# A change to a kernel

A Trainium2 kernel in Tile. Each change is traced through the code before it is run; then its result is given, and at the end why.

## The inputs

From the reference program:

~~~python
D_MODEL = 1024
BATCH = 1
SEQ = 1024
DEPTH = 1
HEAD_DIM = 64
D_MIX = 2 * D_MODEL
A_HEADS = D_MIX // 4 // HEAD_DIM
A_WIDTH = A_HEADS * HEAD_DIM
A_PATTERNS = ((128, 1), (512, 4), (2048, 16))
B_WIDTH = D_MIX // 2
B_HEADS = B_WIDTH // HEAD_DIM
B_GROUPS = 2
B_STATE = 128
B_CONV = 4
B_CHUNK = 128
C_HEADS = D_MIX // 4 // HEAD_DIM
C_KV_HEADS = 2
C_REP = C_HEADS // C_KV_HEADS
C_WIDTH = C_HEADS * HEAD_DIM
C_KV_WIDTH = C_KV_HEADS * HEAD_DIM
C_WINDOW = 128
BAND_BLOCK = 128
NORM_EPS = 1e-6
A_COLS = 4 * A_WIDTH
B_CONV_CH = B_WIDTH + 2 * B_GROUPS * B_STATE
B_COLS = B_WIDTH + B_CONV_CH + B_HEADS
C_COLS = 2 * C_WIDTH + 2 * C_KV_WIDTH
IN_COLS = A_COLS + B_COLS + C_COLS
kernel_name = "hymba_dilated_ssd_sinkswa_trunk"
_drawn_inputs = setup_inputs
def setup_inputs(seed: int = 0) -> dict:
    key = jax.random.key(seed)
    ks = jax.random.split(key, 16)
    f32 = jnp.float32
    x = jax.random.normal(ks[0], (BATCH, SEQ, D_MODEL), f32)
    c = jax.random.normal(ks[1], (BATCH, D_MODEL), f32)
    ada_w = jax.random.normal(ks[2], (DEPTH, D_MODEL, 3 * D_MODEL), f32) * (0.5 * D_MODEL ** -0.5)
    ada_b = jax.random.normal(ks[3], (DEPTH, 3 * D_MODEL), f32) * 0.02
    pre_norm_w = 1.0 + 0.02 * jax.random.normal(ks[4], (DEPTH, D_MODEL), f32)
    post_norm_w = 1.0 + 0.02 * jax.random.normal(ks[5], (DEPTH, D_MODEL), f32)
    w_in = jax.random.normal(ks[6], (DEPTH, D_MODEL, IN_COLS), f32) * D_MODEL ** -0.5
    conv_w = jax.random.normal(ks[7], (DEPTH, B_CONV, B_CONV_CH), f32) * B_CONV ** -0.5
    conv_b = 0.02 * jax.random.normal(ks[8], (DEPTH, B_CONV_CH), f32)
    dt0 = jnp.exp(jax.random.uniform(ks[9], (DEPTH, B_HEADS), f32,
                                     math.log(1e-3), math.log(1e-1)))
    dt_bias = dt0 + jnp.log(-jnp.expm1(-dt0))
    a_log = jnp.log(jax.random.uniform(ks[10], (DEPTH, B_HEADS), f32, 1.0, 16.0))
    d_skip = 1.0 + 0.02 * jax.random.normal(ks[11], (DEPTH, B_HEADS), f32)
    ssm_norm_w = 1.0 + 0.02 * jax.random.normal(ks[12], (DEPTH, B_WIDTH), f32)
    sinks = 0.5 * jax.random.normal(ks[13], (DEPTH, C_HEADS), f32)
    w_out = jax.random.normal(ks[14], (DEPTH, D_MIX, D_MODEL), f32) * D_MIX ** -0.5
    return {"x": x, "c": c, "ada_w": ada_w, "ada_b": ada_b, "pre_norm_w": pre_norm_w,
            "post_norm_w": post_norm_w, "w_in": w_in, "conv_w": conv_w, "conv_b": conv_b,
            "dt_bias": dt_bias, "a_log": a_log, "d_skip": d_skip, "ssm_norm_w": ssm_norm_w,
            "sinks": sinks, "w_out": w_out}
def setup_inputs(seed=0):
    import zlib
    import numpy as np
    out = dict(_drawn_inputs(seed))
    spreads = {}
    factors = {'pre_norm_w': 6.903,
     'post_norm_w': 22.452,
     'conv_b': 64.0,
     'd_skip': 200.0,
     'ssm_norm_w': 200.0,
     'sinks': 200.0}
    for name, (base, spread) in spreads.items():
        noise = np.random.default_rng([zlib.crc32(name.encode()), seed]).standard_normal(out[name].shape)
        drawn = base * np.exp(spread * noise) if base else spread * noise
        out[name] = __import__('jax').numpy.asarray(drawn.astype(out[name].dtype))
    for name, factor in factors.items():
        out[name] = (out[name] * factor).astype(out[name].dtype)
    return out
~~~

## The kernel

This version passes the check below. Parts that the changes do not touch are left out, as marked.

~~~python
import math
from contextlib import ExitStack
import numpy as np
import concourse.bass as bass
import concourse.tile as tile
from concourse import bacc, bass_isa, mybir
from concourse.bass_utils import run_bass_kernel_spmd
from concourse.masks import make_identity
from concourse._compat import with_exitstack
F32 = mybir.dt.float32
F32R = mybir.dt.float32r
AF = mybir.ActivationFunctionType
ALU = mybir.AluOpType
PSUM = bass.MemoryType.PSUM
DRAM = bass.MemoryType.DRAM
P = 128
SEQ = 1024
DM = 1024
NT = SEQ // P
KT = DM // P
IN_COLS = 5904
QA, KA, VA, ZA = 0, 512, 1024, 1536
ZB, XS, BB, CB, DT = 2048, 3072, 4096, 4352, 4608
# ... lines 24 to 45 stand in the diff
    return ap.bitcast(F32)
@with_exitstack
def trunk_kernel(ctx: ExitStack, tc, x, c, ada_w, ada_b, pre_w, post_w, w_in, conv_w, conv_b,
                 dt_bias, a_log, d_skip, ssm_w, sinks, w_out, consts, out):
    nc = tc.nc
    pe, act, dve, pool = nc.tensor, nc.scalar, nc.vector, nc.gpsimd
    const = ctx.enter_context(tc.tile_pool(name="const", bufs=1))
    dram = ctx.enter_context(tc.tile_pool(name="dram", bufs=1, space=DRAM))
    pp = ctx.enter_context(tc.tile_pool(name="pp", bufs=4, space=PSUM))
    pa = ctx.enter_context(tc.tile_pool(name="pa", bufs=2, space=PSUM))
    def bank(tag="s"):
        if tag == "pp":
            t = pp.tile([P, 512], F32, tag="pp", name="pp")
        else:
            t = pa.tile([P, 512], F32, tag=tag, name="pa_" + tag)
        return t
    ident = const.tile([P, P], F32, name="ident")
    make_identity(nc, ident)
    ones = const.tile([P, P], F32, name="ones")
    dve.memset(ones, 1.0)
    zeros = const.tile([P, P], F32, name="zeros")
    dve.memset(zeros, 0.0)
# ... lines 68 to 75 stand in the diff
    h_lo = [hpool.tile([P, SEQ], F32R, name=f"h_lo{i}") for i in range(KT)]
    wpool_cm = tc.tile_pool(name="wpool", bufs=2)
    wpool = wpool_cm.__enter__()
    w_in_v = w_in[0].rearrange("(kt p) n -> p kt n", p=P)
    def load_w(col0, n):
        raw = wpool.tile([P, KT, P], F32, tag="w_raw", name="w_raw")
        hi = wpool.tile([P, KT, P], F32R, tag="w_hi", name="w_hi", bufs=3)
        lo = wpool.tile([P, KT, P], F32R, tag="w_lo", name="w_lo", bufs=3)
        nc.sync.dma_start(raw[:, :, :n], w_in_v[:, :, col0:col0 + n])
        act.copy(hi[:, :, :n], raw[:, :, :n])
        dve.tensor_tensor(lo[:, :, :n], raw[:, :, :n], f32(hi[:, :, :n]), op=ALU.subtract)
        return hi, lo
    def proj_step(ps, hi, lo, kt):
        for i, (w, h) in enumerate(((hi, h_hi), (hi, h_lo), (lo, h_hi))):
            for b in range(2):
                pe.matmul(ps[b], w[:, kt, :], h[kt][:, b * 512:(b + 1) * 512],
                          start=(kt == 0 and i == 0), stop=(kt == KT - 1 and i == 2))
    def proj_t(col0):
        hi, lo = load_w(col0, P)
        ps = [bank("pp"), bank("pp")]
# ... lines 96 to 102 stand in the diff
            raw = wpool.tile([P, 3, 328], F32, tag="w_raw", name="wn_raw")
            o = 0
            for c0, m in pieces:
                nc.sync.dma_start(raw[:, :nk, o:o + m], w_in_v[:, k0:k0 + nk, c0:c0 + m])
                o += m
            hi = wpool.tile([P, 3, 328], F32R, tag="w_hi", name="wn_hi", bufs=3)
            act.copy(hi[:, :nk], raw[:, :nk])
            lo = wpool.tile([P, 3, 328], F32R, tag="w_lo", name="wn_lo", bufs=3)
            dve.tensor_tensor(lo[:, :nk], raw[:, :nk], f32(hi[:, :nk]), op=ALU.subtract)
            tiles.append((hi, lo))
        for tt in range(NT):
            ps = bank("pp")
            ts_ = slice(tt * P, (tt + 1) * P)
# ... lines 116 to 128 stand in the diff
    st = st_cm.__enter__()
    rows1 = st.tile([40, P], F32, name="rows1")
    nc.scalar.dma_start(rows1[0:8, :], c.rearrange("o (t p) -> (o t) p", p=P))
    nc.scalar.dma_start(rows1[8:16, :], pre_w.rearrange("o (t p) -> (o t) p", p=P))
    nc.scalar.dma_start(rows1[16:40, :], ada_b.rearrange("o (t p) -> (o t) p", p=P))
    x_v = x[0].rearrange("(tt p) d -> p tt d", p=P)
    x_sb = st.tile([P, NT, DM], F32, name="x_sb")
    for tt in range(NT):
        nc.sync.dma_start(x_sb[:, tt, :], x_v[:, tt, :])
    ps_c = bank()
    pe.transpose(ps_c[:, :40], rows1, ident[:40, :40])
    cols1 = const.tile([P, 40], F32, name="cols1")
    act.copy(cols1, ps_c[:, :40])
    c_th = st.tile([P, 8], F32, name="c_th")
    act.activation(c_th, cols1[:, 0:8], AF.Tanh, scale=0.5)
    dve.tensor_scalar(c_th, c_th, 1.0, 0.5, op0=ALU.add, op1=ALU.mult)
    c_act = const.tile([P, 8], F32, name="c_act")
# ... lines 146 to 148 left out
    scale_b1 = const.tile([P, 8], F32, name="scale_b1")
    dve.tensor_scalar(scale_b1, cols1[:, 24:32], 1.0, None, op0=ALU.add)
    ssq = st.tile([P, NT], F32, name="ssq")
    rstd = st.tile([P, NT], F32, name="rstd")
    for tt in range(NT):
        sq_junk = st.tile([P, DM], F32, tag="sq_junk", name="sq_junk")
        act.activation(sq_junk, x_sb[:, tt, :], AF.Square, accum_out=ssq[:, tt:tt + 1])
        pool.tensor_scalar(rstd[:, tt:tt + 1], ssq[:, tt:tt + 1], 1.0 / DM, EPS, op0=ALU.mult, op1=ALU.add)
        pool.tensor_tensor(rstd[:, tt:tt + 1], rstd[:, tt:tt + 1], mhalf, op=ALU.pow)
        dve.tensor_scalar(x_sb[:, tt, :], x_sb[:, tt, :], rstd[:, tt:tt + 1], None, op0=ALU.mult)
    ada_v = ada_w[0].rearrange("(kt p) n -> p kt n", p=P)
    first_w = [load_w(BB, P), load_w(CB, P)]
    first_ps = [[bank("pp"), bank("pp")] for _ in range(2)]
    for j in range(KT):
# ... lines 163 to 165 left out
        acc = st.tile([P, 2 * P], F32, tag="ada_acc", name="ada_acc", bufs=2)
        dve.tensor_scalar(acc, ada_t[:, 0], c_act[:, 0:1], None, op0=ALU.mult)
# ... lines 168 to 176 left out
        for b in range(2):
            ps_t = bank()
            for i in range(4):
                pe.transpose(ps_t[:, i * P:(i + 1) * P], x_sb[:, b * 4 + i, j * P:(j + 1) * P], ident)
            hs = slice(b * 512, (b + 1) * 512)
            act.activation(h_hi[j][:, hs], ps_t, AF.Identity, bias=sc[:, 0:1], scale=sc[:, 1:2])
            h_f = st.tile([P, 512], F32, tag="h_f", name="h_f", bufs=2)
            dve.tensor_scalar(h_f, ps_t, sc[:, 1:2], sc[:, 0:1], op0=ALU.mult, op1=ALU.add)
            dve.tensor_tensor(h_lo[j][:, hs], h_f, f32(h_hi[j][:, hs]), op=ALU.subtract)
        for (hi, lo), ps in zip(first_w, first_ps):
            proj_step(ps, hi, lo, j)
    st_cm.__exit__(None, None, None)
    bp_cm = tc.tile_pool(name="bpool", bufs=2)
    bp = bp_cm.__enter__()
    rows2 = bp.tile([68, P], F32, name="rows2", tag="rows2", bufs=1)
# ... lines 192 to 194 left out
    dsk = bp.tile([8, 2], F32, name="dsk", tag="dsk", bufs=1)
    nc.scalar.dma_start(dsk, d_skip.rearrange("o (t h) -> (o t) h", h=2))
    rows3 = bp.tile([8, P], F32, name="rows3", tag="rows3", bufs=1)
    dve.tensor_scalar(rows3.rearrange("t (h p) -> t h p", h=2), fap(dsk, 0, [[1, 2], [0, 64]]), 0.5, None,
                      op0=ALU.mult)
    ps_c = bank()
    pe.transpose(ps_c[:, 0:68], rows2, ident[:68, :68])
    pe.transpose(ps_c[:, 128:136], rows3, ident[:8, :8])
    cols2 = const.tile([P, 68], F32, name="cols2")
    act.copy(cols2, ps_c[:, 0:68])
    d_c = const.tile([P, 8], F32, name="d_c")
    act.copy(d_c, ps_c[:, 128:136])
    ssm_c = const.tile([P, 8], F32, name="ssm_c")
    dve.tensor_scalar(ssm_c, cols2[:, 60:68], 0.5, None, op0=ALU.mult)
    dtb = const.tile([P, 16], F32, name="dtb")
    nc.scalar.dma_start(dtb, row_bcast(dt_bias, 16))
    aneg = const.tile([P, 16], F32, name="aneg")
    nc.scalar.dma_start(aneg, row_bcast(a_log, 16))
    act.activation(aneg, aneg, AF.Exp)
    dve.tensor_scalar(aneg, aneg, -1.0, None, op0=ALU.mult)
    eps_c = const.tile([P, 1], F32, name="eps_c")
# ... lines 216 to 222 stand in the diff
            act.copy(raw[:, 3 + b * 512:3 + (b + 1) * 512], ps[b])
            act.activation(acc[:, hs], ps[b], AF.Identity, bias=cols2[:, 48 + ct:49 + ct],
                           scale=cols2[:, 36 + ct:37 + ct])
        for k in (2, 1, 0):
            dve.scalar_tensor_tensor(acc, raw[:, k:k + SEQ], cols2[:, 12 * k + ct:12 * k + ct + 1], acc,
                                     op0=ALU.mult, op1=ALU.add)
        th = raw[:, 3:3 + SEQ]
        act.activation(th, acc, AF.Tanh, scale=0.5)
        dve.scalar_tensor_tensor(dst, th, 1.0, acc, op0=ALU.add, op1=ALU.mult)
    def gate_tile(pool_, tag, bufs, col0):
        ps = proj_t(col0)
        g = pool_.tile([P, SEQ], F32, tag=tag, name=tag, bufs=bufs)
        for b in range(2):
            hs = slice(b * 512, (b + 1) * 512)
            act.activation(g[:, hs], ps[b], AF.Tanh, scale=0.5)
            dve.scalar_tensor_tensor(g[:, hs], g[:, hs], 1.0, ps[b], op0=ALU.add, op1=ALU.mult)
        return g
    def conv_group(g, first=None):
        bt = bp.tile([P, SEQ], F32, tag="bc", name="bt", bufs=3)
        conv_tile(first[0] if first else proj_t(BB + g * P), 8 + g, bt)
        ct = bp.tile([P, SEQ], F32, tag="bc", name="ct", bufs=3)
        conv_tile(first[1] if first else proj_t(CB + g * P), 10 + g, ct)
        xs = []
        for i in range(4):
            xt = bp.tile([P, SEQ], F32, tag="xs", name="xs", bufs=5)
            conv_tile(proj_t(XS + (4 * g + i) * P), 4 * g + i, xt)
            xs.append(xt)
# ... lines 250 to 258 stand in the diff
    dve.tensor_tensor(dt, dt, fap(dtb, 0, [[0, NT], [1, 16]]), op=ALU.add)
    sp_u = small("sp_u")
    dve.scalar_tensor_tensor(sp_u, dt, -1.0, dt, op0=ALU.mult, op1=ALU.max)
    act.activation(sp_u, sp_u, AF.Exp, scale=-1.0)
    sp_z = small("sp_z")
    dve.tensor_scalar(sp_z, sp_u, 2.0, None, op0=ALU.add)
    dve.reciprocal(sp_z, sp_z)
# ... lines 266 to 268 left out
    dve.tensor_scalar(sp_u, sp_q, 2.0 / 15.0, 2.0 / 13.0, op0=ALU.mult, op1=ALU.add)
    for n in (11, 9, 7, 5, 3, 1):
        dve.tensor_tensor(sp_u, sp_u, sp_q, op=ALU.mult)
        dve.tensor_scalar(sp_u, sp_u, 2.0 / n, None, op0=ALU.add)
    dve.tensor_tensor(sp_u, sp_u, sp_z, op=ALU.mult)
    dve.scalar_tensor_tensor(dt, dt, 0.0, sp_u, op0=ALU.max, op1=ALU.add)
    dta = small("dta")
    dve.tensor_tensor(dta, dt, fap(aneg, 0, [[0, NT], [1, 16]]), op=ALU.mult)
    dta_f = dta.rearrange("p t h -> p (t h)")
    acum = const.tile([P, NT, 16], F32, name="acum")
    acum_f = acum.rearrange("p t h -> p (t h)")
    ps_a = bank()
    pe.matmul(ps_a[:, 0:P], tri, dta_f, start=True, stop=True)
    act.copy(acum_f, ps_a[:, 0:P])
    ps_a2 = bank("o")
    pe.matmul(ps_a2[:, 0:P], ones, dta_f, start=True, stop=True)
    cd = const.tile([P, NT, 16], F32, name="cd")
    act.activation(cd.rearrange("p t h -> p (t h)"), ps_a2[:, 0:P], AF.Exp)
    dte = const.tile([P, NT, 16], F32, name="dte")
    dte_f = dte.rearrange("p t h -> p (t h)")
    dve.tensor_tensor(dte_f, ps_a2[:, 0:P], acum_f, op=ALU.subtract)
    act.activation(dte_f, dte_f, AF.Exp)
    dve.tensor_scalar(dt, dt, 0.125, None, op0=ALU.mult)
    dve.tensor_tensor(dte, dte, dt, op=ALU.mult)
    ps_a3 = bank()
# ... lines 294 to 300 stand in the diff
        bn = bp.tile([P, NT, P], F32, tag="bn", name="bn", bufs=1)
        for b in range(2):
            ps = bank()
            for i in range(4):
                pe.transpose(ps[:, i * P:(i + 1) * P], bt[:, (4 * b + i) * P:(4 * b + i + 1) * P], ident)
            act.copy(bn[:, 4 * b:4 * b + 4, :].rearrange("p t n -> p (t n)"), ps)
        h = bp.tile([P, 512], F32, tag="h", name="h", bufs=1)
        for ch in range(NT):
            cs = slice(ch * P, (ch + 1) * P)
            ab = bp.tile([P, 8, P], F32, tag="ab", name="ab", bufs=3)
            nc.sync.dma_start(ab.rearrange("p h l -> p (h l)"),
                              bass.AP(tensor=at_dram.tensor, offset=at_dram[ch * 16 + h0:ch * 16 + h0 + 1, :].offset,
                                      ap=[[0, P], [1, 8 * P]]))
            if ch:
# ... lines 315 to 322 stand in the diff
            gm = bp.tile([P, P], F32, tag="gm", name="gm")
            dve.tensor_tensor(gm, ps_g[:, 0:P], tri, op=ALU.mult)
            dve.tensor_tensor(ab, ab, fap(gm, 0, [[0, 8], [1, P]]), op=ALU.mult)
            ps_x = bank("o")
            for i in range(4):
                pe.transpose(ps_x[:, i * P:(i + 1) * P], xs[i][:, cs], ident)
            ps_x8 = ps_x.rearrange("p (h d) -> p h d", h=8)
            xdt = bp.tile([P, 8, 64], F32, tag="xdt", name="xdt")
            dve.tensor_tensor(xdt, ps_x8, fap(dt, ch * 16 + h0, [[1, 8], [0, 64]]), op=ALU.mult)
            if ch < NT - 1:
                xde = bp.tile([P, 8, 64], F32, tag="xde", name="xde")
                dve.tensor_tensor(xde, ps_x8, fap(dte, ch * 16 + h0, [[1, 8], [0, 64]]), op=ALU.mult)
            ps_d = bank()
            for i in range(4):
                for r in range(2):
                    pe.matmul(ps_d[64 * r:64 * r + 64, i * P:(i + 1) * P], xdt[:, 2 * i + r, :], ab[:, 2 * i + r, :],
                              start=True, stop=True)
            if ch:
# ... lines 341 to 352 stand in the diff
                if ch == 0:
                    dve.tensor_copy(h, ps_s)
                else:
                    h8 = h.rearrange("p (h d) -> p h d", h=8)
                    dve.tensor_tensor(h8, h8, fap(cd, ch * 16 + h0, [[1, 8], [0, 64]]), op=ALU.mult)
                    dve.tensor_tensor(h, h, ps_s, op=ALU.add)
# ... lines 359 to 381 stand in the diff
    ssd_group(1, *grp1)
    finish_group(1, grp1[2])
# ... lines 384 to 414 stand in the diff
            hs = slice(b * 512, (b + 1) * 512)
            act.copy(q[d:d + 64, hs], ps[b][r:r + 64, :])
            dve.tensor_tensor(q[64 - d:128 - d, hs], ps[b][r:r + 64, :], f32(q[d:d + 64, hs]), op=ALU.subtract)
# ... lines 418 to 568 stand in the diff
    op = ctx.enter_context(tc.tile_pool(name="opool", bufs=2))
    gpw = op.tile([P, DM], F32, tag="gpw", name="gpw", bufs=1)
    gacc = op.tile([P, DM], F32, tag="gacc", name="gacc", bufs=1)
    for k in range(KT):
# ... lines 573 to 576 left out
        else:
            dve.scalar_tensor_tensor(gacc, g_t, c_act[:, k:k + 1], gacc, op0=ALU.mult, op1=ALU.add)
    gb = op.tile([P, DM], F32, tag="g_t", name="gb")
    nc.scalar.dma_start(gb, bass.AP(tensor=ada_b.tensor, offset=ada_b[0:1, 2 * DM:].offset, ap=[[0, P], [1, DM]]))
    for b in range(2):
        hs = slice(b * 512, (b + 1) * 512)
        ps = bank()
        pe.matmul(ps, ones, gacc[:, hs], start=True, stop=True)
        dve.tensor_tensor(gpw[:, hs], ps, gb[:, hs], op=ALU.add)
    pw = op.tile([P, DM], F32, tag="g_t", name="pw")
    nc.scalar.dma_start(pw, row_bcast(post_w, DM))
# ... lines 588 to 590 left out
    for kt in order:
        raw = op.tile([P, DM], F32, tag="wo_raw", name="wo_raw")
        nc.sync.dma_start(raw, w_out[0][kt * P:(kt + 1) * P, :])
        hi = op.tile([P, DM], F32R, name=f"wo_hi{kt}", bufs=1)
        act.copy(hi, raw)
        lo = op.tile([P, DM], F32R, name=f"wo_lo{kt}", bufs=1)
        dve.tensor_tensor(lo, raw, f32(hi), op=ALU.subtract)
        wo[kt] = (hi, lo)
    def finish_rows(tt, ps):
        ysb = op.tile([P, DM], F32, tag="ysb", name="ysb")
        xr = op.tile([P, DM], F32, tag="xr", name="xr")
        nc.scalar.dma_start(xr, x_v[:, tt, :])
        sq = op.tile([P, 2], F32, tag="sq", name="sq")
        for b in range(2):
            hs = slice(b * 512, (b + 1) * 512)
            act.activation(ysb[:, hs], ps[b], AF.Square, accum_out=sq[:, b:b + 1])
            dve.tensor_tensor(ysb[:, hs], ps[b], gpw[:, hs], op=ALU.mult)
        rs = op.tile([P, 1], F32, tag="rs", name="rs")
        pool.tensor_tensor(rs, sq[:, 0:1], sq[:, 1:2], op=ALU.add)
        pool.tensor_scalar(rs, rs, 1.0 / DM, EPS, op0=ALU.mult, op1=ALU.add)
# ... lines 611 to 625 stand in the diff
                    hs = slice(b * 512, (b + 1) * 512)
                    for m, (s_, w_) in enumerate(((yh, hi), (yh, lo), (yl, hi))):
                        pe.matmul(pss[i][b], s_[:, i * P:(i + 1) * P], w_[:, hs],
                                  start=(n == 0 and m == 0), stop=(n == 15 and m == 2))
        for i in range(2):
            finish_rows(t0 + i, pss[i])
def kernel(x, c, ada_w, ada_b, pre_norm_w, post_norm_w, w_in, conv_w, conv_b, dt_bias, a_log, d_skip,
           ssm_norm_w, sinks, w_out):
    arrays = {"x": x, "c": c, "ada_w": ada_w, "ada_b": ada_b, "pre_norm_w": pre_norm_w, "post_norm_w": post_norm_w,
              "w_in": w_in, "conv_w": conv_w, "conv_b": conv_b, "dt_bias": dt_bias, "a_log": a_log,
              "d_skip": d_skip, "ssm_norm_w": ssm_norm_w, "sinks": sinks, "w_out": w_out,
              "consts": shape_constants()}
    arrays = {n: np.ascontiguousarray(a) for n, a in arrays.items()}
# ... lines 639 to 645 left out
~~~

## The check

Each version is built for the chip and then run in the instruction-level simulator with its race detector on. The run must end, and the outputs must be finite and agree with the reference within bounds. A version can fail by a data race, a semaphore race, a deadlock, NaN or inf, wrong values, a read of memory that it has not written, or a refusal by the build. The simulator fills memory that was never written with NaN and refuses most reads of bytes that still belong to an earlier tile. Tile gives a tile its slot at its first write; tiles of one tag take their slots in the order in which the code first writes them, while other ready work may be reordered; a deadlock over slots is found when the kernel is built.

## Change 1, to the kernel above

~~~diff
--- before.py
+++ after.py
@@ -24,22 +24,16 @@
 QC, ZC, KC, VC = 4624, 5136, 5648, 5776
 NEG = -1.0e30
 EPS = 1e-6
-MASKA_W = 1152
-MASKC_W = 256
-CONST_W = MASKA_W + MASKC_W + P
+BLK = 192
+NEAR_W, CLS_W = 256, 384
 def shape_constants():
     p = np.arange(P)[:, None]
-    d = np.arange(MASKA_W)[None, :] - P - p
-    mult = (
-        ((d >= 0) & (d <= 128)).astype(np.int64)
-        + ((d >= 0) & (d <= 512) & (d % 4 == 0))
-        + ((d >= 0) & (d <= 2048) & (d % 16 == 0))
-    )
-    mask_a = np.where(mult > 0, 8.0 * np.log(np.maximum(mult, 1)), NEG)
-    dc = np.arange(MASKC_W)[None, :] - p
-    mask_c = np.where((dc >= 0) & (dc <= 128), 0.0, NEG)
-    tri = (p <= np.arange(P)[None, :]).astype(np.float64)
-    return np.concatenate([mask_a, mask_c, tri], axis=1).astype(np.float32)
+    d = np.arange(NEAR_W)[None, :] - p
+    near = np.where((d >= 0) & (d <= 128), 0.0, NEG)
+    mult = ((d >= 0) & (d <= 128)).astype(np.int64) + ((d >= 0) & (d <= 512) & (d % 4 == 0))
+    cls = np.where(mult > 0, 8.0 * np.log(np.maximum(mult, 1)), NEG)
+    tri = np.where(d[:, :P] >= 0, 1.0, 0.0)
+    return np.concatenate([near, cls[:, :P], cls, tri], axis=1).astype(np.float32)
 def fap(ap, off, dims):
     return bass.AP(tensor=ap.tensor, offset=ap.offset + off, ap=[list(ap.ap[0])] + [list(d) for d in dims])
 def f32(ap):
@@ -68,8 +62,16 @@
     mhalf = const.tile([P, 1], F32, name="mhalf")
     dve.memset(mhalf, -0.5)
     tri = const.tile([P, P], F32, name="tri")
-    nc.scalar.dma_start(tri, consts[:, MASKA_W + MASKC_W:])
+    nc.scalar.dma_start(tri, consts[:, NEAR_W + CLS_W:])
     y_dram = [dram.tile([P, SEQ], F32, name=f"y_dram{i}") for i in range(16)]
+    z_dram = [dram.tile([P, SEQ], F32, name=f"z_dram{i}") for i in range(8)]
+    v_dram = dram.tile([SEQ, 6 * BLK], F32, name="v_dram")
+    l_dram = [dram.tile([2, SEQ], F32, name=f"l_dram{i}") for i in range(8)]
+    m_dram = [dram.tile([2, SEQ], F32, name=f"m_dram{i}") for i in range(4)]
+    r_dram = [dram.tile([2, SEQ], F32, name=f"r_dram{i}") for i in range(8)]
+    ss_dram = [dram.tile([1, SEQ], F32, name=f"ss_dram{i}") for i in range(2)]
+    rs_dram = [dram.tile([1, SEQ], F32, name=f"rs_dram{i}") for i in range(2)]
+    at_dram = dram.tile([P, P], F32, name="at_dram")
     hpool_cm = tc.tile_pool(name="hpool", bufs=1)
     hpool = hpool_cm.__enter__()
     h_hi = [hpool.tile([P, SEQ], F32R, name=f"h_hi{i}") for i in range(KT)]
@@ -96,7 +98,7 @@
         for kt in range(KT):
             proj_step(ps, hi, lo, kt)
         return ps
-    def proj_n(pieces, n, voff, dt_n):
+    def proj_n(pieces, n, evac):
         tiles = []
         for k0 in range(0, KT, 3):
             nk = min(3, KT - k0)
@@ -116,13 +118,9 @@
             for kt in range(KT):
                 hi, lo = tiles[kt // 3]
                 for i, (h, w) in enumerate(((h_hi, hi), (h_hi, lo), (h_lo, hi))):
-                    pe.matmul(ps[:, :n], h[kt][:, ts_], w[:, kt % 3, :],
+                    pe.matmul(ps[:, :n], h[kt][:, ts_], w[:, kt % 3, :n],
                               start=(kt == 0 and i == 0), stop=(kt == KT - 1 and i == 2))
-            if dt_n:
-                dve.tensor_copy(dt[:, tt, :], ps[:, :dt_n])
-            vst = wpool.tile([P, 328], F32, tag="vst", name="vst", bufs=1)
-            act.copy(vst[:, :n - dt_n], ps[:, dt_n:n])
-            nc.sync.dma_start(v_dram[tt * P:(tt + 1) * P, voff:voff + n - dt_n], vst[:, :n - dt_n])
+            evac(tt, ps)
     def row_bcast(ap, n):
         return bass.AP(tensor=ap.tensor, offset=ap.offset, ap=[[0, P], [1, n]])
     st_cm = tc.tile_pool(name="startup", bufs=1)
@@ -216,7 +214,7 @@
     dve.memset(eps_c, EPS)
     def conv_tile(ps, ct, dst):
         raw = bp.tile([P, SEQ + 4], F32, tag="conv_raw", name="conv_raw")
-        acc = bp.tile([P, SEQ], F32, tag="conv_acc", name="conv_acc")
+        acc = dst
         pool.memset(raw[:, 0:3], 0.0)
         for b in range(2):
             hs = slice(b * 512, (b + 1) * 512)
@@ -250,9 +248,16 @@
         return bt, ct, xs
     grp0 = conv_group(0, first_ps)
     dt = const.tile([P, NT, 16], F32, name="dt")
-    v_dram = dram.tile([SEQ, 640], F32, name="v_dram")
-    proj_n([(DT, 16), (VC, P), (VA, 184)], 328, 0, 16)
-    proj_n([(VA + 184, 328)], 328, 312, 0)
+    v_st1 = bp.tile([P, 632], F32, tag="v_st1", name="v_st1", bufs=1)
+    pool.memset(v_st1, 1.0)
+    def evac_n1(tt, ps):
+        dve.tensor_copy(dt[:, tt, :], ps[:, 0:16])
+        act.copy(fap(v_st1, 0, [[BLK, 2], [1, 64]]), fap(ps, 16, [[64, 2], [1, 64]]))
+        act.copy(fap(v_st1, P, [[BLK, 2], [1, 64]]), fap(ps, 16, [[64, 2], [1, 64]]))
+        act.copy(fap(v_st1, 2 * BLK, [[P, 2], [1, 64]]), fap(ps, 144, [[64, 2], [1, 64]]))
+        act.copy(v_st1[:, 3 * BLK:3 * BLK + 56], ps[:, 272:328])
+        nc.sync.dma_start(v_dram[tt * P:(tt + 1) * P, 0:632], v_st1)
+    proj_n([(DT, 16), (VC, P), (VA, 184)], 328, evac_n1)
     def small(name):
         t = bp.tile([P, NT, 16], F32, name=name, tag="sm_" + name, bufs=1)
         return t
@@ -294,7 +299,6 @@
     pe.transpose(ps_a3[:, 0:P], acum_f, ident)
     acum_t = bp.tile([P, P], F32, tag="acum_t", name="acum_t", bufs=1)
     act.copy(acum_t, ps_a3[:, 0:P])
-    at_dram = dram.tile([P, P], F32, name="at_dram")
     nc.sync.dma_start(at_dram, acum_t)
     def ssd_group(g, bt, ct, xs):
         h0 = 8 * g
@@ -315,8 +319,9 @@
                 e = bp.tile([P, 4, P], F32, tag="e", name="e")
                 for r in range(2):
                     act.activation(e[64 * r:64 * r + 64], fap(ab[64 * r:64 * r + 64], r * P, [[2 * P, 4], [1, P]]), AF.Exp)
-            dve.tensor_tensor(ab, ab, fap(acum, ch * 16 + h0, [[1, 8], [0, P]]), op=ALU.subtract)
-            dve.tensor_scalar(ab, ab, 0.0, None, op0=ALU.min)
+            for i in range(8):
+                dve.tensor_scalar(ab[:, i, :], ab[:, i, :], acum[:, ch, h0 + i:h0 + i + 1], 0.0,
+                                  op0=ALU.subtract, op1=ALU.min)
             act.activation(ab, ab, AF.Exp)
             ps_g = bank()
             pe.matmul(ps_g[:, 0:P], bt[:, cs], ct[:, cs], start=True, stop=True)
@@ -341,12 +346,12 @@
                 ps_o = bank("o")
                 for i in range(4):
                     pe.matmul(ps_o[:, i * P:(i + 1) * P], h[:, i * P:(i + 1) * P], ct[:, cs], start=True, stop=True)
-                dve.tensor_tensor(e.rearrange("p h l -> p (h l)"), ps_o, e.rearrange("p h l -> p (h l)"), op=ALU.mult)
+                e_f = e.rearrange("p h l -> p (h l)")
+                dve.tensor_tensor(e_f, ps_o, e_f, op=ALU.mult)
+                dve.tensor_tensor(e_f, ps_d, e_f, op=ALU.add)
             for i in range(4):
                 dve.scalar_tensor_tensor(xs[i][:, cs], xs[i][:, cs], d_c[:, 4 * g + i:4 * g + i + 1],
-                                         ps_d[:, i * P:(i + 1) * P], op0=ALU.mult, op1=ALU.add)
-                if ch:
-                    dve.tensor_tensor(xs[i][:, cs], xs[i][:, cs], e[:, i, :], op=ALU.add)
+                                         e[:, i, :] if ch else ps_d[:, i * P:(i + 1) * P], op0=ALU.mult, op1=ALU.add)
             if ch < NT - 1:
                 ps_s = bank()
                 pe.matmul(ps_s, bn[:, ch, :], xde.rearrange("p h d -> p (h d)"), start=True, stop=True)
@@ -359,23 +364,26 @@
     def finish_group(g, xs):
         ssum = bp.tile([P, SEQ], F32, tag="ssum", name="ssum", bufs=1)
         for i in range(4):
-            z2 = gate_tile(bp, "z2", 3, ZB + (4 * g + i) * P)
+            z2 = gate_tile(bp, "z2", 2, ZB + (4 * g + i) * P)
             dve.tensor_tensor(xs[i], xs[i], z2, op=ALU.mult)
             if i == 0:
                 act.activation(ssum, xs[i], AF.Square)
             else:
                 act.activation(z2, xs[i], AF.Square)
-                dve.tensor_tensor(ssum, ssum, z2, op=ALU.add)
-        rs = bp.tile([P, SEQ], F32, tag="z2", name="rs", bufs=3)
+                pool.tensor_tensor(ssum, ssum, z2, op=ALU.add)
+            nc.sync.dma_start(y_dram[4 + 4 * g + i], xs[i])
+        sr = bp.tile([1, SEQ], F32, tag="sr", name="sr", bufs=1)
         for b in range(2):
             hs = slice(b * 512, (b + 1) * 512)
             ps = bank()
-            pe.matmul(ps, ones, ssum[:, hs], start=True, stop=True)
-            act.activation(rs[:, hs], ps, AF.Sqrt, bias=eps_c, scale=1.0 / (4 * 512))
-            dve.reciprocal(rs[:, hs], rs[:, hs])
-        for i in range(4):
-            dve.scalar_tensor_tensor(xs[i], xs[i], ssm_c[:, 4 * g + i:4 * g + i + 1], rs, op0=ALU.mult, op1=ALU.mult)
-            nc.sync.dma_start(y_dram[4 + 4 * g + i], xs[i])
+            pe.matmul(ps[0:1, :], ones[:, 0:1], ssum[:, hs], start=True, stop=True)
+            act.copy(sr[:, hs], ps[0:1, :])
+        nc.sync.dma_start(ss_dram[g], sr)
+        st8 = const.tile([P, 8], F32, name=f"st8_{g}")
+        nc.sync.dma_start(st8, ss_dram[g].rearrange("o (p j) -> (o p) j", j=8))
+        dve.tensor_scalar(st8, st8, 1.0 / (4 * 512), EPS, op0=ALU.mult, op1=ALU.add)
+        pool.tensor_tensor(st8, st8, fap(mhalf, 0, [[0, 8]]), op=ALU.pow)
+        nc.sync.dma_start(rs_dram[g].rearrange("o (p j) -> (o p) j", j=8), st8)
     ssd_group(0, *grp0)
     finish_group(0, grp0[2])
     grp1 = conv_group(1)
@@ -384,31 +392,37 @@
     bp_cm.__exit__(None, None, None)
     ap_cm = tc.tile_pool(name="apool", bufs=2)
     ap = ap_cm.__enter__()
-    mask_a = ap.tile([P, MASKA_W], F32, tag="mask_a", name="mask_a", bufs=1)
-    nc.sync.dma_start(mask_a, consts[:, 0:MASKA_W])
-    mask_c = ap.tile([P, MASKC_W], F32, tag="mask_c", name="mask_c", bufs=1)
-    nc.sync.dma_start(mask_c, consts[:, MASKA_W:MASKA_W + MASKC_W])
-    sink_b = ap.tile([P, 8], F32, tag="sink_b", name="sink_b", bufs=1)
+    masks = ap.tile([P, NEAR_W + CLS_W], F32, tag="masks", name="masks", bufs=1)
+    nc.sync.dma_start(masks, consts[:, 0:NEAR_W + CLS_W])
+    sink_b = const.tile([P, 8], F32, name="sink_b")
     nc.scalar.dma_start(sink_b, row_bcast(sinks, 8))
-    sink8 = ap.tile([P, 8], F32, tag="sink8", name="sink8", bufs=1)
+    sink8 = const.tile([P, 8], F32, name="sink8")
     dve.tensor_scalar(sink8, sink_b, 8.0, None, op0=ALU.mult)
-    v_v = v_dram.rearrange("(tt p) n -> p tt n", p=P)
-    def v_tile(cols, dup):
-        w = 64 if dup else P
-        vh = ap.tile([P, NT, 192], F32R, tag="v_hi", name="v_hi")
-        vl = ap.tile([P, NT, 192], F32R, tag="v_lo", name="v_lo")
-        dve.tensor_copy(vh[:, :, 64:128], fap(ones, 0, [[0, NT], [1, 64]]))
-        dve.tensor_copy(vl[:, :, 64:128], fap(zeros, 0, [[0, NT], [1, 64]]))
-        for b in range(2):
-            bs = slice(4 * b, 4 * b + 4)
-            stg = ap.tile([P, 4, w], F32, tag="v_st", name="v_st", bufs=1)
-            nc.sync.dma_start(stg, v_v[:, bs, cols:cols + w])
-            for r in range(2):
-                o = 128 * r
-                src = stg if dup else stg[:, :, 64 * r:64 * r + 64]
-                act.copy(vh[:, bs, o:o + 64], src)
-                dve.tensor_tensor(vl[:, bs, o:o + 64], src, f32(vh[:, bs, o:o + 64]), op=ALU.subtract)
-        return vh, vl
+    k_lo = []
+    for d in (0, 64):
+        kl = ap.tile([P, SEQ], F32R, tag=f"k_lo{d}", name=f"k_lo{d}", bufs=1)
+        for i in range(8):
+            dve.tensor_copy(kl[64 - d:128 - d, i * P:(i + 1) * P], zeros[64 - d:128 - d, :])
+        k_lo.append(kl)
+    v_st2 = ap.tile([P, 520], F32, tag="v_st2", name="v_st2", bufs=1)
+    pool.memset(v_st2, 1.0)
+    def evac_n2(tt, ps):
+        act.copy(v_st2[:, 0:8], ps[:, 0:8])
+        act.copy(v_st2[:, 72:136], ps[:, 8:72])
+        for i in range(2):
+            act.copy(fap(v_st2, 136 + BLK * i, [[P, 2], [1, 64]]), fap(ps, 72 + P * i, [[64, 2], [1, 64]]))
+        nc.sync.dma_start(v_dram[tt * P:(tt + 1) * P, 632:1152], v_st2)
+    proj_n([(VA + 184, 328)], 328, evac_n2)
+    def v_near(blk):
+        v = ap.tile([P, NT, BLK], F32, tag="v", name="v_near", bufs=3)
+        nc.sync.dma_start(v, v_dram.rearrange("(tt p) n -> p tt n", p=P)[:, :, blk * BLK:(blk + 1) * BLK])
+        return v
+    def v_class(blk):
+        v = ap.tile([P, NT, BLK], F32, tag="v", name="v_class", bufs=3)
+        src = v_dram.rearrange("(kb p r) n -> p kb r n", p=P, r=4)
+        for kb in range(2):
+            nc.sync.dma_start(v[:, 4 * kb:4 * kb + 4, :], src[:, kb, :, blk * BLK:(blk + 1) * BLK])
+        return v
     def q_stack(ps, r, d):
         q = ap.tile([P, SEQ], F32R, tag="q_st", name="q_st", bufs=3)
         for b in range(2):
@@ -418,151 +432,138 @@
         return q
     def k_stacks(ps, d):
         kh = ap.tile([P, SEQ], F32R, tag="k_hi", name="k_hi")
-        kl = ap.tile([P, SEQ], F32R, tag="k_lo", name="k_lo")
-        o = 64 - d
-        for i in range(8):
-            pool.tensor_copy(kl[o:o + 64, i * P:(i + 1) * P], zeros[o:o + 64, :])
+        kl = k_lo[d // 64]
         for b in range(2):
             hs = slice(b * 512, (b + 1) * 512)
             act.copy(kh[d:d + 64, hs], ps[b][d:d + 64, :])
-            act.copy(kh[o:o + 64, hs], ps[b][d:d + 64, :])
+            act.copy(kh[64 - d:128 - d, hs], ps[b][d:d + 64, :])
             dve.tensor_tensor(kl[d:d + 64, hs], ps[b][d:d + 64, :], f32(kh[d:d + 64, hs]), op=ALU.subtract)
         return kh, kl
-    def split_p(t, sizes):
-        res = []
-        ends = np.cumsum(sizes)
-        for m, e_ in zip(sizes, ends):
-            o = int(e_) - m
-            ph = ap.tile([P, 512], F32R, tag="p_hi", name="p_hi", bufs=3)
-            act.copy(ph[:, :m], t[:, o:o + m])
-            pl = ap.tile([P, 512], F32R, tag="p_lo", name="p_lo", bufs=3)
-            dve.tensor_tensor(pl[:, :m], t[:, o:o + m], f32(ph[:, :m]), op=ALU.subtract)
-            res.append((ph, pl))
-        return res
-    def pv(dst, vh, vl, kb, r, ph, pl, start, stop):
-        lo_v = vl[:, kb, 64:192] if r else vl[:, kb, 0:64]
-        lo_d = dst if r else dst[0:64]
-        st_ = vh[:, kb, 64 * r:64 * r + 128]
-        pe.matmul(dst, st_, ph, start=start, stop=False, skip_group_check=True)
-        pe.matmul(dst, st_, pl, start=False, stop=False, skip_group_check=True)
-        pe.matmul(lo_d, lo_v, ph, start=False, stop=stop, skip_group_check=True)
-    def scores(dst, kh, kl, kb, q, qs):
-        ks = slice(kb * P, (kb + 1) * P)
-        pe.matmul(dst, kh[:, ks], q[:, qs], start=True, stop=False)
-        pe.matmul(dst, kl[:, ks], q[:, qs], start=False, stop=True)
-    def head_c(head, q, kh, kl, vh, vl, y):
-        r = head % 2
-        t = ap.tile([P, 2 * SEQ], F32, tag="t", name="t")
+    def attn_head(r, q, ks, vn, vc, o_dst, l_dst, sink=None, m_dst=None):
+        kh, kl = ks
+        t = ap.tile([P, 27 * P], F32, tag="t", name="t")
+        co = 15 * P
+        def scores(dst, k_ap, q_ap):
+            for i, k in enumerate((kh, kl)):
+                pe.matmul(dst, k_ap(k), q_ap, start=(i == 0), stop=(i == 1))
         for kp in range(4):
             ps = bank()
             for i in range(2):
                 kb = 2 * kp + i
                 n = P if kb == 7 else 256
-                scores(ps[:, 256 * i:256 * i + n], kh, kl, kb, q, slice(kb * P, kb * P + n))
+                scores(ps[:, 256 * i:256 * i + n], lambda k: k[:, kb * P:(kb + 1) * P], q[:, kb * P:kb * P + n])
             if kp < 3:
-                dve.tensor_tensor(t[:, 512 * kp:512 * kp + 512], ps, fap(mask_c, 0, [[0, 2], [1, 256]]), op=ALU.add)
+                dve.tensor_tensor(t[:, 512 * kp:512 * kp + 512], ps, fap(masks, 0, [[0, 2], [1, 256]]), op=ALU.add)
             else:
-                dve.tensor_tensor(t[:, 1536:1792], ps[:, 0:256], mask_c, op=ALU.add)
-                dve.tensor_tensor(t[:, 1792:1920], ps[:, 256:384], mask_c[:, 0:P], op=ALU.add)
-        for b in range(2):
+                dve.tensor_tensor(t[:, 1536:1792], ps[:, 0:256], masks[:, 0:256], op=ALU.add)
+                dve.tensor_tensor(t[:, 1792:1920], ps[:, 256:384], masks[:, 0:P], op=ALU.add)
+        if vc is not None:
+            for c_ in range(4):
+                ps = bank()
+                q_ap = fap(q, c_, [[4, 256]])
+                for kb in range(2):
+                    scores(ps[:, 256 - 256 * kb:512 - 256 * kb], lambda k: fap(k, 512 * kb + c_, [[4, P]]), q_ap)
+                dve.tensor_tensor(t[:, co + CLS_W * c_:co + CLS_W * (c_ + 1)], ps[:, P:512],
+                                  masks[:, NEAR_W:NEAR_W + CLS_W], op=ALU.add)
+        for b in range(2):
+            hs = slice(512 * b, 512 * b + 512)
             mx = ap.tile([P, 512], F32, tag="mx", name="mx")
             mb = ap.tile([P, 512], F32, tag="mb", name="mb")
-            j0 = 4 * b
-            if b == 0:
-                dve.tensor_copy(mx[:, 0:P], t[:, 0:P])
-                dve.tensor_tensor(mx[:, P:512], fap(t, P, [[256, 3], [1, P]]), fap(t, 256, [[256, 3], [1, P]]), op=ALU.max)
+            near0 = 7 * P * b
+            n_near = 3 + b
+            prev, diag = (fap(t, P + 768 * b + P * i, [[256, n_near], [1, P]]) for i in range(2))
+            mxn = mx if b else mx[:, P:512]
+            if sink is not None:
+                dve.scalar_tensor_tensor(mxn, prev, sink8[:, sink:sink + 1], diag, op0=ALU.max, op1=ALU.max)
             else:
-                dve.tensor_tensor(mx, fap(t, 7 * P, [[256, 4], [1, P]]), fap(t, 8 * P, [[256, 4], [1, P]]), op=ALU.max)
+                dve.tensor_tensor(mxn, prev, diag, op=ALU.max)
+            if vc is None:
+                if b == 0:
+                    dve.tensor_scalar(mx[:, 0:P], t[:, 0:P], sink8[:, sink:sink + 1], None, op0=ALU.max)
+            else:
+                if b == 0:
+                    early = fap(t, co + P, [[1, P], [CLS_W, 4]])
+                    dve.tensor_tensor(mx[:, P:512], mx[:, P:512], fap(t, co + P + 32, [[1, 96], [CLS_W, 4]]), op=ALU.max)
+                    dve.tensor_tensor(mx[:, 0:P], t[:, 0:P], fap(t, co + P, [[1, 32], [CLS_W, 4]]), op=ALU.max)
+                else:
+                    dve.tensor_tensor(mx, mx, fap(t, co, [[1, P], [CLS_W, 4]]), op=ALU.max)
+                    dve.tensor_tensor(mx, mx, fap(t, co + 256, [[1, P], [CLS_W, 4]]), op=ALU.max)
             pool.partition_all_reduce(mb, mx, P, bass_isa.ReduceOp.max)
-            dve.tensor_scalar(mb, mb, sink8[:, head:head + 1], None, op0=ALU.max)
-            act.activation(mx, mb, AF.Exp, bias=sink_b[:, head:head + 1], scale=-0.125)
             if b == 0:
                 dve.tensor_tensor(t[:, 0:P], t[:, 0:P], mb[:, 0:P], op=ALU.subtract)
-                tv, mv = fap(t, P, [[256, 3], [P, 2], [1, P]]), fap(mb, P, [[P, 3], [0, 2], [1, P]])
-                lo, hi = 0, 7 * P
+            tv = fap(t, P + 768 * b, [[256, n_near], [P, 2], [1, P]])
+            dve.tensor_tensor(tv, tv, fap(mb, 0 if b else P, [[P, n_near], [0, 2], [1, P]]), op=ALU.subtract)
+            nv = t[:, near0:near0 + (8 if b else 7) * P]
+            act.activation(nv, nv, AF.Exp, scale=0.125)
+            if vc is not None:
+                if b == 0:
+                    tv = fap(t, co + P, [[CLS_W, 4], [1, P]])
+                    mv = fap(mb, 0, [[1, 4], [4, P]])
+                else:
+                    tv = fap(t, co, [[CLS_W, 4], [256, 2], [1, P]])
+                    mv = fap(mb, 0, [[1, 4], [0, 2], [4, P]])
+                dve.tensor_tensor(tv, tv, mv, op=ALU.subtract)
+                act.activation(tv, tv, AF.Exp, scale=0.125)
+            o_ps = bank("o")
+            vs = slice(64 * r, 64 * r + 128)
+            mm = []
+            if b == 0:
+                near = [(0, 0, 2), (1, 2, 2), (2, 4, 2), (3, 6, 1)]
             else:
-                tv, mv = fap(t, 7 * P, [[256, 4], [P, 2], [1, P]]), fap(mb, 0, [[P, 4], [0, 2], [1, P]])
-                lo, hi = 7 * P, 15 * P
-            dve.tensor_tensor(tv, tv, mv, op=ALU.subtract)
-            act.activation(t[:, lo:hi], t[:, lo:hi], AF.Exp, scale=0.125)
-            o_ps = bank("o")
-            if b == 0:
-                sizes = [512, 384]
-                mm = [(0, 0, 2, 0, 0), (1, 1, 2, 0, 2), (2, 2, 2, 1, 0), (3, 3, 1, 1, 2)]
-            else:
-                sizes = [384, 512, 128]
-                mm = [(3, 0, 1, 0, 0), (4, 0, 2, 0, 1), (5, 1, 2, 1, 0), (6, 2, 2, 1, 2), (7, 3, 1, 2, 0)]
-            pieces = split_p(t[:, lo:hi], sizes)
-            for i, (kb, col, n, pc, off) in enumerate(mm):
-                ph, pl = (a[:, off * P:(off + n) * P] for a in pieces[pc])
-                pv(o_ps[:, col * P:(col + n) * P], vh, vl, kb, r, ph, pl, i == 0, i == len(mm) - 1)
-            hs = slice(512 * b, 512 * b + 512)
-            rv, rl = slice(64 * r, 64 * r + 64), slice(64 - 64 * r, 128 - 64 * r)
-            dve.tensor_tensor(mx[rv], o_ps[rl], mx[rv], op=ALU.add)
-            dve.tensor_scalar(mx[rv], mx[rv], 2.0, None, op0=ALU.mult)
-            dve.reciprocal(mx[rv], mx[rv])
-            dve.tensor_tensor(y[rv, hs], y[rv, hs], mx[rv], op=ALU.mult)
-            dve.tensor_tensor(y[rv, hs], y[rv, hs], o_ps[rv], op=ALU.mult)
-    def head_a(qt, q, kh, kl, vh, vl, r):
-        nb = 2 * qt + 2
-        qs = slice(qt * 256, qt * 256 + 256)
-        t = ap.tile([P, 2 * SEQ], F32, tag="t", name="t")
-        for kp in range(nb // 2):
-            ps = bank()
-            for i in range(2):
-                scores(ps[:, 256 * i:256 * i + 256], kh, kl, 2 * kp + 1 - i, q, qs)
-            x0 = 256 * qt - P * (2 * kp + 1) + P
-            dve.tensor_tensor(t[:, 512 * kp:512 * kp + 512], ps, fap(mask_a, x0, [[P, 2], [1, 256]]), op=ALU.add)
-        n = nb * 256
-        mx = ap.tile([P, 512], F32, tag="mx", name="mxa")
-        mb = ap.tile([P, 256], F32, tag="mb", name="mba")
-        w = 512 if qt else 256
-        dve.tensor_tensor(mx[:, 0:w], t[:, 0:w], t[:, w:2 * w], op=ALU.max)
-        for o in range(2 * w, n, w):
-            dve.tensor_tensor(mx, mx, t[:, o:o + w], op=ALU.max)
-        if qt:
-            dve.tensor_tensor(mx[:, 0:256], mx[:, 0:256], mx[:, 256:512], op=ALU.max)
-        pool.partition_all_reduce(mb, mx[:, 0:256], P, bass_isa.ReduceOp.max)
-        tv = t[:, 0:n].rearrange("p (b q) -> p b q", q=256)
-        dve.tensor_tensor(tv, tv, fap(mb, 0, [[0, nb], [1, 256]]), op=ALU.subtract)
-        act.activation(t[:, 0:n], t[:, 0:n], AF.Exp, scale=0.125)
-        o_ps = bank("o")
-        for kp, (ph, pl) in enumerate(split_p(t, [512] * (n // 512))):
-            for i in range(2):
-                pv(o_ps[:, 0:256], vh, vl, 2 * kp + 1 - i, r, ph[:, 256 * i:256 * i + 256], pl[:, 256 * i:256 * i + 256],
-                   kp == 0 and i == 0, kp == nb // 2 - 1 and i == 1)
-        return o_ps
+                near = [(3, 7, 1), (4, 8, 2), (5, 10, 2), (6, 12, 2), (7, 14, 1)]
+            for kb, blk, n in near:
+                col = max(kb - 4 * b, 0)
+                mm.append((o_ps[:, col * P:(col + n) * P], vn[:, kb, vs], t[:, blk * P:(blk + n) * P]))
+            if vc is not None:
+                for c_ in range(4):
+                    for kb in range(1 + b):
+                        off = co + CLS_W * c_ + (P + P * b if kb == 0 else 0)
+                        mm.append((fap(o_ps, c_, [[4, P]]), vc[:, 4 * kb + c_, vs], t[:, off:off + P]))
+            for i, (dst, st_, mv) in enumerate(mm):
+                pe.matmul(dst, st_, mv, start=(i == 0), stop=(i == len(mm) - 1), skip_group_check=True)
+            osb = ap.tile([P, 512], F32, tag="osb", name="osb")
+            act.copy(osb, o_ps)
+            nc.sync.dma_start(o_dst[64 * r:64 * r + 64, hs], osb[64 * r:64 * r + 64])
+            nc.sync.dma_start(l_dst[r:r + 1, hs], osb[64 - 64 * r:65 - 64 * r])
+            if m_dst is not None:
+                nc.sync.dma_start(m_dst[r:r + 1, hs], mb[0:1])
+    def rows8(d):
+        return d.rearrange("h (p j) -> p h j", j=8)
+    def denominators(pr, sink=None):
+        lr = ap.tile([P, 2, 8], F32, tag="lr", name="lr")
+        nc.sync.dma_start(lr, rows8(l_dram[pr]))
+        if sink is not None:
+            mr = ap.tile([P, 2, 8], F32, tag="mr", name="mr")
+            nc.sync.dma_start(mr, rows8(m_dram[pr - 4]))
+            dve.scalar_tensor_tensor(mr, mr, -0.125, fap(sink_b, sink, [[1, 2], [0, 8]]), op0=ALU.mult, op1=ALU.add)
+            act.activation(mr, mr, AF.Exp)
+            dve.tensor_tensor(lr, lr, mr, op=ALU.add)
+        dve.tensor_scalar(lr, lr, 2.0, None, op0=ALU.mult)
+        dve.reciprocal(lr, lr)
+        nc.sync.dma_start(rows8(r_dram[pr]), lr)
     ps_k = proj_t(KC)
     k_c = [k_stacks(ps_k, 0), k_stacks(ps_k, 64)]
     for pr in range(4):
         kv = pr // 2
         if pr % 2 == 0:
-            v_c = v_tile(64 * kv, True)
-        y = gate_tile(ap, "y", 2, ZC + pr * P)
+            v_c = v_near(kv)
         ps_q = proj_t(QC + pr * P)
         for r in range(2):
             q = q_stack(ps_q, 64 * r, 64 * kv)
-            head_c(2 * pr + r, q, *k_c[kv], *v_c, y)
-        nc.sync.dma_start(y_dram[12 + pr], y)
+            attn_head(r, q, k_c[kv], v_c, None, y_dram[12 + pr], l_dram[4 + pr], sink=2 * pr + r, m_dst=m_dram[pr])
+        denominators(4 + pr, sink=2 * pr)
     for pr in range(4):
-        v_a = v_tile(P + pr * P, False)
+        vn, vc = v_near(2 + pr), v_class(2 + pr)
         ps_k = proj_t(KA + pr * P)
         ks = [k_stacks(ps_k, 0), k_stacks(ps_k, 64)]
         ps_q = proj_t(QA + pr * P)
-        qq = [q_stack(ps_q, 0, 0), q_stack(ps_q, 64, 64)]
-        y = gate_tile(ap, "y", 2, ZA + pr * P)
-        for qt in range(4):
-            hs = slice(qt * 256, qt * 256 + 256)
-            o_e = head_a(qt, qq[0], *ks[0], *v_a, 0)
-            rr = ap.tile([P, 256], F32, tag="rr", name="rr", bufs=1)
-            act.mul(rr[0:64], o_e[64:128, 0:256], 2.0)
-            o_o = head_a(qt, qq[1], *ks[1], *v_a, 1)
-            act.mul(rr[64:128], o_o[0:64, 0:256], 2.0)
-            dve.reciprocal(rr, rr)
-            dve.tensor_tensor(y[:, hs], y[:, hs], rr, op=ALU.mult)
-            dve.tensor_tensor(y[0:64, hs], y[0:64, hs], o_e[0:64, 0:256], op=ALU.mult)
-            dve.tensor_tensor(y[64:128, hs], y[64:128, hs], o_o[64:128, 0:256], op=ALU.mult)
-        nc.sync.dma_start(y_dram[pr], y)
+        for r in range(2):
+            q = q_stack(ps_q, 64 * r, 64 * r)
+            attn_head(r, q, ks[r], vn, vc, y_dram[pr], l_dram[pr])
+        denominators(pr)
+    for pr in range(8):
+        g = gate_tile(ap, "z_st", 2, (ZA + pr * P) if pr < 4 else (ZC + (pr - 4) * P))
+        nc.sync.dma_start(z_dram[pr], g)
     ap_cm.__exit__(None, None, None)
     wpool_cm.__exit__(None, None, None)
     hpool_cm.__exit__(None, None, None)
@@ -611,15 +612,36 @@
         pool.tensor_tensor(rs, rs, mhalf, op=ALU.pow)
         dve.scalar_tensor_tensor(xr, ysb, rs, xr, op0=ALU.mult, op1=ALU.add)
         nc.sync.dma_start(out[0][tt * P:(tt + 1) * P, :], xr)
+    rsb = []
+    for g in range(2):
+        t = op.tile([P, SEQ], F32, name=f"rsb{g}", bufs=1)
+        nc.scalar.dma_start(t, row_bcast(rs_dram[g], SEQ))
+        rsb.append(t)
+    def branch_rows(kt, c0, n):
+        yr = op.tile([P, n], F32, tag="y_raw", name="y_raw", bufs=4)
+        nc.sync.dma_start(yr, y_dram[kt][:, c0:c0 + n])
+        if 4 <= kt < 12:
+            dve.scalar_tensor_tensor(yr, yr, ssm_c[:, kt - 4:kt - 3], rsb[(kt - 4) // 4][:, c0:c0 + n],
+                                     op0=ALU.mult, op1=ALU.mult)
+        else:
+            pr = kt if kt < 4 else kt - 8
+            zr = op.tile([P, n], F32, tag="z_raw", name="z_raw", bufs=3)
+            nc.sync.dma_start(zr, z_dram[pr][:, c0:c0 + n])
+            rr = op.tile([P, n], F32, tag="r_raw", name="r_raw", bufs=3)
+            for h_ in range(2):
+                src = r_dram[pr][h_:h_ + 1, c0:c0 + n]
+                nc.sync.dma_start(rr[64 * h_:64 * h_ + 64], bass.AP(tensor=src.tensor, offset=src.offset, ap=[[0, 64], [1, n]]))
+            dve.tensor_tensor(yr, yr, zr, op=ALU.mult)
+            dve.tensor_tensor(yr, yr, rr, op=ALU.mult)
+        yh = op.tile([P, n], F32R, tag="y_hi", name="y_hi", bufs=4)
+        act.copy(yh, yr)
+        yl = op.tile([P, n], F32R, tag="y_lo", name="y_lo", bufs=4)
+        dve.tensor_tensor(yl, yr, f32(yh), op=ALU.subtract)
+        return yh, yl
     for t0 in range(0, NT, 2):
         pss = [[bank("pp"), bank("pp")] if (t0 // 2) % 2 == 0 else [bank("s"), bank("o")] for _ in range(2)]
         for n, kt in enumerate(order):
-            yr = op.tile([P, 256], F32, tag="y_raw", name="y_raw", bufs=4)
-            nc.sync.dma_start(yr, y_dram[kt][:, t0 * P:(t0 + 2) * P])
-            yh = op.tile([P, 256], F32R, tag="y_hi", name="y_hi", bufs=4)
-            act.copy(yh, yr)
-            yl = op.tile([P, 256], F32R, tag="y_lo", name="y_lo", bufs=4)
-            dve.tensor_tensor(yl, yr, f32(yh), op=ALU.subtract)
+            yh, yl = branch_rows(kt, t0 * P, 256)
             hi, lo = wo[kt]
             for i in range(2):
                 for b in range(2):
~~~

### Trace

1. Hunks in order.
- Constants: `near` 256, `cls[:, :P]` 128, `cls` 256, `tri` 128. `CONST_W` is gone.
- New DRAM tiles: z, l, m, r, ss, rs. `at_dram` moves up.
- `proj_n` takes an `evac` callback.
- `conv_tile` accumulates in `dst`.
- `v_st1` replaces `vst`.
- SSD: `ab` is shifted per head, and `e` gathers `ps_d`.
- `finish_group`: the norm row goes through `ss_dram`/`rs_dram`, and `z2` drops to 2 buffers.
- Attention: a single `attn_head` with near and class blocks, fp32 PV, unnormalised output and separate denominators.
- `branch_rows` normalises and gates at the end.

2. Constants. Do the slices still match? `tri` reads from 256+384=640 and the array is 768 wide, so 128 columns remain, with 1 where col >= p. `masks` takes 0:640. Whether the hidden tail of `kernel` uses `CONST_W` is not printed; `arrays` carries the array itself. The printed lines show no use.

3. V layout. `v_dram` is 6*192=1152 wide. In `evac_n1`, V of kv 0/1 goes to columns 0 and 192, and again to 128 and 320. A heads 0/1 from ps 144 and 208 go to 384 and 512. The first 56 columns of head 2 go to 576..631 from ps 272..327. `v_st2` starts at 632: `0:8` finishes head 2 (632..639), 8:72 stays ones (640..703), and 72:136 is head 3 (704..767) from ps 8..71. i=0 puts heads 4/5 at 136 and 264 from ps 72 and 136. i=1 puts heads 6/7 at 328 and 456 from ps 200 and 264, ending at 519 and 327. Every block is V, ones, V. `memset(…, 1.0)` precedes the copies and no copy touches the ones columns, so all 1152 columns are written before `v_near(0)`, which stands after the second `proj_n`. One staging buffer is reused for 8 rows; Tile orders each copy behind the previous DMA by tile access.

4. `conv_tile`. Does `acc = dst` lose a value? `th` goes to `raw`, and the last line computes (th+1)*acc elementwise into the same bytes. Slots: `bc` has 3, and the fourth tile (ct of group 1) waits for bt of group 0, whose last readers are in `ssd_group(0)`, earlier in the code. `xs` has 5: group 1's second tile waits for group 0's first, which ends with its `y_dram` DMA. There is no cycle.

5. SSD. `acum[:, ch, h0+i:h0+i+1]` is a [P,1] scalar; subtract then min 0 is the old pair fused. For ch=0, `e` is not defined, and the conditional picks `ps_d`. For ch=1 and ch=7, e becomes ps_o*e+ps_d, then xs*d+e: the same sum. Each DVE instruction has one PSUM input, as the Trainium skill's PSUM page demands.

6. `finish_group`. ones[:,0:1] against `ssum` gives one row, `ps[0:1, :]`. Both halves fill `sr`, which goes to DRAM and returns as [128,8]. pow -0.5 of ssum/2048+EPS equals the old Sqrt and reciprocal. `rs_dram` is written whole, then row-broadcast into `rsb`. `ssm_c` (with its 0.5) is applied in `branch_rows` at index kt-4, group (kt-4)//4. The unscaled `xs` is what the DMA stores, so nothing is scaled twice.

7. K and Q. `k_lo[d//64]` has zeros at 64-d:128-d, and `k_stacks` rewrites only d:d+64. kh·(qhi+qlo) plus klo·qhi is the old product. Later pairs overwrite klo after earlier scores read it; the tile is the same, so its accesses are ordered.

8. Near scores. kb writes at 256*kb, with kb=7 only 128 wide, ending at 1920 = 15*128 = `co`. b=0: `prev` starts at 128, 384, 640 and `diag` at 256, 512, 768, for q blocks 1..3; block 0 is t[:,0:P]. b=1: prev 896.., diag 1024.., four each. Subtraction uses mb offset P for b=0 and 0 for b=1. Exp covers 0:896 and 896:1920.

9. Class scores. Query 4j+c, key 512kb+4p+c. kb=0 sits in ps 256:512 and kb=1 in 0:256; columns 128:512 are kept: kb1 with j 128..255, kb0 with j 0..127, kb0 with j 128..255. The mask is cls[:128], then cls[0:256], matching j-128-p and j-p. Multiplicity: class distance <=128 is the old d<=512, d%4; class distance %4 is old d%16. Near adds the first pattern, so the sum equals the old `mult`. Size: 1920+4*384 = 3456 = 27*128. The max for b=0 reads co+P for j 0..31 and co+P+32 for 96 j, both in query order; b=1 reads co and co+256. `mv` [[1,4],[4,P]] gives q=c+4j. All of `mx` is written before the all-reduce.

10. PV in one bank. b=0: columns 0:256, 128:384, 256:512, 384:512. b=1: first 0:128, then 0:256, 128:384, 256:512, 384:512. Does a single start spoil later columns? The PSUM page states that a matmul without `first_mm` overwrites where the bit is clear and adds where it is set, so new columns overwrite and old ones add. Class outputs step by 4 at offset c_, all inside 512 and all already written. Offsets: b=0 kb0 +128; b=1 kb0 +256, kb1 +0, matching step 9. `vc[:, 4*kb+c_]` matches `v_class`. Both operands are F32, a legal pair.

11. Output rows. r=0: O in 0:64, sum in row 64. r=1: sum in row 0, O in 64:128. `osb` slices agree. Sink: the max includes 8*sink, then exp(sink - m/8) is added, so a large sink gives 1 and not overflow, and the denominator stays positive. The final product is O * 2·silu(z) / (2·den). z index 4..7 uses ZC, r_dram 4..7 the C pairs, and y_dram[12+pr] pairs with kt-8. All l, m and r rows are written for r 0/1 and b 0/1.

12. New operand forms. `scalar_tensor_tensor(mxn, prev, …, diag)` has a 2-D output against 3-D inputs of 384 or 512 elements. The removed code gave `tensor_tensor` that same mix; for this builder the Trainium skill does not say. Element counts agree. F32R operands of step 4 stay element-aligned; no printed rule forbids them.

13. Space at the end. wo hi/lo 131072; gpw, gacc 8192; g_t, wo_raw, ysb, xr 32768; y_raw, y_hi, y_lo 12288; z_raw, r_raw 6144; rsb 8192: 198656 bytes. Const adds about 5200, giving about 203900 against about 212,800. Attention: h 65536, weights 32768, apool about 100100, const 5200: about 203600. Both fit by about 9 KB. PSUM remains 4+2+2 banks.

14. `v` slots, 3 of them: C uses two; A's first pair takes the third and C's first. Every later one waits on an earlier pair's matmuls. No cycle.

15. Weighing. No step leaves a fault. The riskiest access is the strided class accumulation in `o_ps`, closed by `start=(i == 0)` with near blocks that cover all 512 columns first. What remains is builder acceptance of the mixed-rank `scalar_tensor_tensor`, the step-4 F32R operands and hidden lines. The forecast is that it passes.

Verdict before the run: it passes the check (chance of passing: 80 in 100).

### Result

The version passed the check.

## Why change 1 passed

A near version produced NaN or inf:

~~~text
NonfiniteError: dt.float32@ab_1281_set:[[1024, 128], [1, 128]]_acted has 6270 nonfinite elements, 38.26904296875%
~~~

From that version to this one:

~~~diff
--- before.py
+++ after.py
@@ -298,6 +298,4 @@
     ps_a3 = bank()
     pe.transpose(ps_a3[:, 0:P], acum_f, ident)
-    nacum = const.tile([P, NT, 16], F32, name="nacum")
-    dve.tensor_scalar(nacum, acum, -1.0, None, op0=ALU.mult)
     acum_t = bp.tile([P, P], F32, tag="acum_t", name="acum_t", bufs=1)
     act.copy(acum_t, ps_a3[:, 0:P])
@@ -323,10 +321,12 @@
                     act.activation(e[64 * r:64 * r + 64], fap(ab[64 * r:64 * r + 64], r * P, [[2 * P, 4], [1, P]]), AF.Exp)
             for i in range(8):
-                act.activation(ab[:, i, :], ab[:, i, :], AF.Exp, bias=nacum[:, ch, h0 + i:h0 + i + 1])
+                dve.tensor_scalar(ab[:, i, :], ab[:, i, :], acum[:, ch, h0 + i:h0 + i + 1], 0.0,
+                                  op0=ALU.subtract, op1=ALU.min)
+            act.activation(ab, ab, AF.Exp)
             ps_g = bank()
             pe.matmul(ps_g[:, 0:P], bt[:, cs], ct[:, cs], start=True, stop=True)
             gm = bp.tile([P, P], F32, tag="gm", name="gm")
             dve.tensor_tensor(gm, ps_g[:, 0:P], tri, op=ALU.mult)
-            dve.scalar_tensor_tensor(ab, ab, 1.0, fap(gm, 0, [[0, 8], [1, P]]), op0=ALU.min, op1=ALU.mult)
+            dve.tensor_tensor(ab, ab, fap(gm, 0, [[0, 8], [1, P]]), op=ALU.mult)
             ps_x = bank("o")
             for i in range(4):
~~~

The weak place is the decay in `ssd_group`. `ab` holds the cumulative sum of column l, and `acum[:, ch, h0 + i:h0 + i + 1]` that of partition p. `dta` is `dt` times the negative `aneg`, so the sum falls along the sequence: for l >= p the difference is at most 0, while for l < p it is positive and can grow past what fp32 exp can hold. The mask `tri` acts only later, through `gm`.

This version subtracts and clamps with `op0=ALU.subtract, op1=ALU.min` against 0.0, and only then runs `act.activation(ab, ab, AF.Exp)`. Every exponential is at most 1, and masked entries become 1 times 0.

The near version put the difference straight into Exp with `bias=nacum[...]` and applied `ALU.min` with 1.0 afterwards. The message names an `ab` view with row step 1024 and 128 columns, one head slice of [P, 8, P], marked `_acted`. 6270 of 16384 is 38.27 percent, fewer than the 8128 entries with l < p, as expected if only the larger differences overflow. Overflow rather than NaN is likely; the message does not tell them apart.

The deciding rule comes from the message: the check refuses a nonfinite intermediate. On the chip the later min would likely hide an inf; not run.

The trace in hindsight. Step 5 decided it: "Subtract then min 0 is the old pair fused" is correct, and it is what keeps Exp bounded. The step did not say what the clamp prevents. Step 15 named the strided class accumulation as the riskiest access; the near version broke in the decay exponent instead.

The pass settles, for this checker, the mixed-rank `scalar_tensor_tensor` of step 12, the F32R class operands of step 9 and the bank accumulation of step 10. Step 2 rested partly on the unprinted tail of `kernel`. The totals of step 13 recount to 198656 bytes for the final pool, without the small `sq` and `rs` tiles, and 100128 for the attention pool.

To carry over. When a subtraction, clamp and Exp are fused or reordered ahead of a causal mask, check that the clamp still precedes Exp for the masked entries: where the difference is past what fp32 exp can hold, a clamp after Exp leaves a nonfinite intermediate that this check refuses.
